# A change to a kernel

A Trainium2 kernel in raw Bass. Each change is traced through the code before it is run; then its result is given, and at the end why.

## The inputs

From the reference program:

~~~python
D_MODEL = 2048
BATCH = 1
SEQ = 256
DEPTH = 2
CHUNK = 64
EPS = 1e-6
M_HEADS = 8
M_DV = D_MODEL // 2 // M_HEADS
M_DK = M_DV // 2
M_CONV = 4
G_HEADS = 4
G_DV = D_MODEL // 2 // G_HEADS
G_DK = G_DV // 2
G_RANK = 16
G_TAU = 16.0
S5_GROUP = 16
S5_GROUPS = D_MODEL // S5_GROUP
S5_STATE = 64
D_FF = ((8 * D_MODEL) // 3 + 127) // 128 * 128
FFN_CONV = 3
M_QK = M_HEADS * M_DK
M_V = M_HEADS * M_DV
G_QK = G_HEADS * G_DK
G_V = G_HEADS * G_DV
SPLITS = (M_QK, M_QK, M_V, M_V, M_HEADS, M_HEADS, G_QK, G_QK, G_V, G_V, G_RANK)
SPLIT_IDX = tuple(np.cumsum(SPLITS)[:-1].tolist())
IN_WIDTH = sum(SPLITS)
MIX_WIDTH = M_V + G_V
N_EVEN = (DEPTH + 1) // 2
N_ODD = DEPTH // 2
kernel_name = "hybrid_mlstm_gla_s5_streaming_encoder"
~~~

The reference program's inputs, by name, type and shape:

~~~text
x: float32 [1, 256, 2048]
norm_mix: float32 [2, 2048]
norm_ffn: float32 [2, 2048]
ffn_w_up: float32 [2, 2048, 11008]
ffn_conv_w: float32 [2, 3, 11008]
ffn_conv_b: float32 [2, 11008]
ffn_w_down: float32 [2, 5504, 2048]
norm_final: float32 [2048]
w_in: float32 [1, 2048, 6176]
m_conv_w: float32 [1, 4, 1024]
m_conv_b: float32 [1, 1024]
m_b_igate: float32 [1, 8]
m_b_fgate: float32 [1, 8]
m_head_norm: float32 [1, 1024]
g_w_gate: float32 [1, 16, 512]
g_b_gate: float32 [1, 512]
g_head_norm: float32 [1, 1024]
w_out: float32 [1, 2048, 2048]
s5_lambda_re: float32 [1, 128, 64]
s5_lambda_im: float32 [1, 128, 64]
s5_log_dt: float32 [1, 128]
s5_b_re: float32 [1, 128, 64, 16]
s5_b_im: float32 [1, 128, 64, 16]
s5_c_re: float32 [1, 128, 16, 64]
s5_c_im: float32 [1, 128, 16, 64]
s5_d: float32 [1, 2048]
s5_w_glu: float32 [1, 2048, 2048]
s5_b_glu: float32 [1, 2048]
~~~

## The kernel

This version passes the check below. Parts that the changes do not touch are left out, as marked.

~~~python
import math
from contextlib import ExitStack, contextmanager
import concourse.bass as bass
from concourse import mybir
P = 128
D = 2048
L = 256
KT = D // P
FF = ((8 * D) // 3 + P - 1) // P * P
FT = FF // P
EPS = 1e-6
M_HEADS, M_DV, M_DK = 8, 128, 64
G_HEADS, G_DV, G_DK, G_RANK, G_TAU = 4, 256, 128, 16, 16.0
HEADS = M_HEADS + G_HEADS
G_ROW = 32
ROWS = G_ROW + HEADS
S5_P, S5_N = 16, 64
S5_G = D // S5_P
PAIRS = S5_G // 2
T5 = 4
# ... lines 21 to 27 stand in the diff
RING = 4
LEAD = 2
LEAD_DN = 3
DOWN_BLOCKS = [8, 7, 7, 7, 7, 7]
ROT_FREE = 19
XA = 8
IN_TILES = 49
B_IN, B_OUT = 0, 2 * IN_TILES
B_UP0 = B_OUT + 2 * KT
B_DN0 = B_UP0 + 4 * FT
B_GLU = B_DN0 + 6 * KT
B_UP1 = B_GLU + 2 * KT
B_DN1 = B_UP1 + 4 * FT
B_END = B_DN1 + 6 * KT
V_GROUPS, V_BLOCKS = 4, 8
Q_OUT = IN_TILES - KT
Q_UP0 = Q_OUT + KT
Q_DN0 = Q_UP0 + 2 * FT
Q_GLU = Q_DN0 + KT
Q_UP1 = Q_GLU + KT
Q_DN1 = Q_UP1 + 2 * FT
N_UP0 = Q_OUT - 1
N_GLU = N_UP0 + 2 * FT
N_UP1 = N_GLU + KT
COLS = {}
_at = 0
for _name, _n in (("g_mix0", KT), ("g_ffn0", KT), ("g_mix1", KT), ("g_ffn1", KT), ("g_final", KT),
                  ("up0", FT * 8), ("up1", FT * 8), ("mconv", 8 * 5), ("b_i", 1), ("b_f", 1),
                  ("b_g", G_HEADS), ("g_mhead", M_HEADS), ("g_ghead", 2 * G_HEADS), ("s5_d", KT),
                  ("b_glu", KT), ("gqk_scale", 2 * G_HEADS),
                  ("inv_dv", 1), ("eps_row", 1), ("one", 1), ("eps", 1)):
    COLS[_name] = _at
    _at += _n
NCOLS = _at
class Chain:
    def __init__(self, eng, sem):
        self.eng, self.sem, self.n, self.off = eng, sem, 0, 0
    def __call__(self, ins):
        self.n += 1
        ins.then_inc(self.sem, 1)
# ... lines 68 to 76 left out
def hybrid_encoder(nc, t, out):
    f32, f32r, i32, u32 = mybir.dt.float32, mybir.dt.float32r, mybir.dt.int32, mybir.dt.uint32
    ACT, ALU = mybir.ActivationFunctionType, mybir.AluOpType
    V, A, G, TE = nc.vector, nc.scalar, nc.gpsimd, nc.tensor
    MUL, ADD, SUB, MAX, MIN = ALU.mult, ALU.add, ALU.subtract, ALU.max, ALU.min
    ctx = ExitStack()
    with ctx:
        def sem(name):
            return ctx.enter_context(nc.semaphore(name))
# ... lines 86 to 112 left out
        ones = sb("ones", [P, P])
        strip = sb("strip", [P, 2 * HEADS - 1])
        ssq = sb("ssq", [P, L])
        root_t, rstd_t = sb("root_t", [P, L // P]), sb("rstd_t", [P, L // P])
        sqt = sb("sqt", [P, L])
        rstd = sb("rstd", [P, L])
# ... lines 119 to 133 left out
        hb_glu = sb("hb_glu", [P, KT])
# ... lines 135 to 161 left out
        with ExitStack() as phase:
            fin_pad = ph("fin_pad", [P, XA, 2, L])
            fin = ph("fin", [P, KT, L])
# ... lines 165 to 167 left out
        pb = psum[2:8]
        def col(name, j=0, n=P):
            return par[0:n, COLS[name] + j:COLS[name] + j + 1]
        ones_l = ones[:, 0:1].broadcast_to([P, L])
# ... lines 172 to 181 left out
        dd, rss, rr = rstd[0:M_HEADS, :], sqt_root[0:ROWS, :], ssq[0:ROWS, :]
# ... lines 183 to 195 left out
        rr5 = rstd[:, 0:C5]
        def tiles(x, k0, k1):
            return x[:, k0:k1, :].rearrange("p k (j c) -> p j k c", j=T5)
# ... lines 199 to 210 left out
        tile_read = sem("tile_read")
        low_done, conv_new = sem("low_done"), sem("conv_new")
        gate_new, glu_new = sem("gate_new"), sem("glu_new")
        consts_ready, masks_ready = sem("consts_ready"), sem("masks_ready")
        act_chain, dve_chain, pool_chain = sem("act_chain"), sem("dve_chain"), sem("pool_chain")
        ssq_ready, norm_sum, norm_root = sem("ssq_ready"), sem("norm_sum"), sem("norm_root")
        last_square = sem("last_square")
        norm_diag, norm_wide = sem("norm_diag"), sem("norm_wide")
        xh_new, xl_new = sem("xh_new"), sem("xl_new")
        poly_new = sem("poly_new")
        gains_in, gl_new, qk_scaled, sum_scaled = sem("gains_in"), sem("gl_new"), sem("qk_scaled"), sem("sum_scaled")
        tanh_done = sem("tanh_done")
        qk_tap = sem("qk_tap")
        scaled_new, tap_new = sem("scaled_new"), sem("tap_new")
        a_new, ah_new, al_new = sem("a_new"), sem("ah_new"), sem("al_new")
        fin_gain = sem("fin_gain")
        fin_new, out_sem = sem("fin_new"), sem("out_sem")
        s5_kt_new, s5_kt_turned = sem("s5_kt_new"), sem("s5_kt_turned")
        s5_p_out, x_free = sem("s5_p_out"), sem("x_free")
        s5_dt_new, s5_cq_new = sem("s5_dt_new"), sem("s5_cq_new")
        s5_b_new, s5_pt_new, s5_bd_new = sem("s5_b_new"), sem("s5_pt_new"), sem("s5_bd_new")
        bc_full = [sem("bc_full0"), sem("bc_full1")]
        s5_dma_p, s5_dma_t = sem("s5_dma_p"), sem("s5_dma_t")
        s5_dma_c = [sem("s5_dma_c0"), sem("s5_dma_c1")]
        rot_new, rot_whole, rot_out = sem("rot_new"), sem("rot_whole"), sem("rot_out")
        z_done, neg2_new, ln_done, lf_new = sem("z_done"), sem("neg2_new"), sem("ln_done"), sem("lf_new")
        rows_new, em_new, a_turned, a_t_new = sem("rows_new"), sem("em_new"), sem("a_turned"), sem("a_t_new")
        v_staged, v_copied = sem("v_staged"), sem("v_copied")
        gla_x, gla_e, gla_qk = sem("gla_x"), sem("gla_e"), sem("gla_qk")
        gla_mm, gla_copied = sem("gla_mm"), sem("gla_copied")
        nm_bc, xe_new, e_new, e_masked = sem("nm_bc"), sem("xe_new"), sem("e_new"), sem("e_masked")
        s_done, st_new, num_done, num_read = sem("s_done"), sem("st_new"), sem("num_done"), sem("num_read")
        rows_done, dd_new, root_rows = sem("rows_done"), sem("dd_new"), sem("root_rows")
        rr_new, rr_bc = sem("rr_new"), sem("rr_bc")
        mix_new, mixh_new, mixl_new = sem("mix_new"), sem("mixh_new"), sem("mixl_new")
        dd_square, gated_new = sem("dd_square"), sem("gated_new")
        us_new, u_out, uk_new = sem("us_new"), sem("u_out"), sem("uk_new")
        u_in = [sem(f"u_in{x}") for x in range(KT // 2)]
        p_full, c_full, t_full, rot_full = ([sem(f"{x}_full{s}") for s in range(SLOTS)] for x in ("p", "c", "t", "rot"))
# ... lines 250 to 255 stand in the diff
        def place(b0, n, j):
            return (b0 + j) % RING, (b0 + j) // RING + 1, n // RING
        def act_split(a, b0, n, i, js):
            for j in js:
                s, first, per = place(b0, n, j)
                a.wait_ge(raw_full[s], 16 * first + 16 * per * i)
                if b0 + j >= RING or not isinstance(i, int):
                    a.wait_ge(block_used, b0 + j - RING + 1 + n * i)
                A.activation(hi[:, s, :], raw[:, s, :], ACT.Copy).then_inc(hi_done, 1)
        def dve_split(v, b0, n, i, js):
            for j in js:
                s, _, _ = place(b0, n, j)
                v.wait_ge(hi_done, b0 + j + 1 + n * i)
                V.tensor_tensor(lo[:, s, :], raw[:, s, :], hi[:, s, :].bitcast(f32),
                                SUB).then_inc(lo_done, 1)
        def pe_tile(p, b0, n, i, j0, q, q_i, blocks, x2, ready, step=None):
            bank = acc[q % 2]
            if q >= 2 or not isinstance(q_i, int):
                p.wait_ge(tile_read, q - 1 + q_i)
            k, total = 0, sum(blocks)
            for m, nk in enumerate(blocks):
                s, _, _ = place(b0, n, j0 + m)
                p.wait_ge(lo_done, b0 + j0 + m + 1 + n * i)
                ready(k + nk)
                for x in range(nk):
                    w = slice(x * P, x * P + P)
                    if step is not None:
                        step(k)
                    if k == 0:
                        TE.matmul(bank[:, :], hi[:, s, w], x2(k)[:, :, :], start=True, stop=False)
                        last = TE.matmul(bank[:, L:], lo[:, s, w], x2(k)[:, 0, :], start=False, stop=False)
                    else:
                        TE.matmul(bank[:, L:], lo[:, s, w], x2(k)[:, 0, :], start=False, stop=False)
                        last = TE.matmul(bank[:, :], hi[:, s, w], x2(k)[:, :, :], start=False,
                                         stop=k == total - 1)
                    k += 1
                last.then_inc(block_used, 1)
        def low_half(a, q, used, **kw):
            a.wait_ge(block_used, used)
            A.activation(lowt[:, q % 2, :], acc[q % 2][:, L:], ACT.Copy, **kw).then_inc(low_done, 1)
# ... lines 296 to 309 left out
        def pe_norm(p, n):
            p.wait_ge(ssq_ready, n - 1)
            p.wait_ge(last_square, n - 1 if n < 3 else n - 2)
            for x in range(L // P):
                TE.matmul(pb[5][:, x:x + 1], ssq[:, x * P:(x + 1) * P], ones[:, 0:1], start=True, stop=False)
                last = TE.matmul(pb[5][:, x:x + 1], sqt_root[:, x * P:(x + 1) * P], ones[:, 0:1], start=False, stop=True)
            last.then_inc(norm_sum, 1)
        def pe_norm_wide(p, n):
            p.wait_ge(norm_diag, n if n < 3 else n - 1)
            TE.matmul(pb[5][:, L:], ones[:, :], rstd[:, :], start=True, stop=True).then_inc(norm_wide, 1)
        def act_norm(a, n):
            a.wait_ge(norm_sum, n)
            A.activation(root_t[:, :], pb[5][:, 0:L // P], ACT.Sqrt, bias=col("eps"),
# ... lines 323 to 329 left out
        def dve_diag(v, chain, n):
            v.wait_ge(norm_root, n)
            chain(V.reciprocal(rstd_t[:, :], root_t[:, :]))
            for x in range(L // P):
                last = V.tensor_scalar(rstd[:, x * P:(x + 1) * P], ident[:, :], rstd_t[:, x:x + 1], None, MUL)
            last.then_inc(norm_diag, 1)
        def dve_spread(v, n):
            v.wait_ge(norm_wide, n if n < 3 else n - 1)
# ... lines 338 to 342 left out
        def gain_high(a, layer, k, done, value):
            a.wait_ge(done, value)
            A.activation(xh_of(layer)[:, bass.ds(k, 1), :], h[:, bass.ds(k, 1), :], ACT.Copy,
# ... lines 346 to 353 left out
        def _(sp):
            sp.dma_start(par[:, 0:KT], t["par"][:, 0:KT]).then_inc(gains_in, 16)
            def load_x(q):
                sp.dma_start(h[:, 4 * q:4 * q + 4, :], t["x"][:, 4 * q:4 * q + 4, :]).then_inc(x_in[q], 16)
            load_x(0)
            sp.dma_start(lam[:, :, :], t["lam"]).then_inc(s5_in, 16)
            def fetch(b0, n, i, j, src, width):
                s, _, _ = place(b0, n, j)
                if b0 + j >= RING or not isinstance(i, int):
                    sp.wait_ge(lo_done, b0 + j - RING + 1 + n * i)
                sp.dma_start(raw[:, s, 0:width], src).then_inc(raw_full[s], 16)
            def fetch_columns(name, b0, blocks, base=0):
# ... lines 366 to 368 left out
                with sp.Fori(1, blocks // 4) as i:
# ... lines 370 to 373 left out
            def fetch_down(name, b0, before=None, start=0):
                w = t[name]
                def pair(i):
                    for m in range(2):
# ... lines 378 to 381 left out
                        for j, nk in enumerate(DOWN_BLOCKS):
# ... lines 383 to 388 left out
                with sp.Fori(start, KT // 2) as i:
                    pair(i)
            def load_bc(i, s):
                kt = 2 * i + s
                if isinstance(i, int):
                    sp.wait_ge(x_free, 1)
                else:
                    sp.wait_ge(s5_kt_new, kt - 1)
                    sp.wait_ge(s5_pt_new, kt - 1)
                for part, name in enumerate(("s5_b", "s5_c")):
                    sp.dma_start(bc_in[:, s, part, :, :, :].rearrange("p m a n -> p (m a n)"),
# ... lines 400 to 407 left out
            sp.dma_start(par[:, KT:], t["par"][:, KT:]).then_inc(params_in, 16)
            sp.dma_start(wg, t["g_w_gate"]).then_inc(gate_in, 16)
# ... lines 410 to 416 left out
            def load_u(x):
                sp.wait_ge(u_out, 16 * (x + 1))
                sp.dma_start(uu[:, x // 2, :, x % 2 * 2:x % 2 * 2 + 2, :].rearrange("p m k c -> p m (k c)"),
                             u_dram[x, :, :].rearrange("(m x) (j n) -> (x j) m n", m=4, j=T5)).then_inc(u_in[x], 16)
            def load_p(kt):
                s = kt % SLOTS
                sp.wait_ge(s5_dma_p, 32 * (kt + 1))
                if kt >= SLOTS:
                    sp.wait_ge(x_done, kt - SLOTS + 1)
                sp.dma_start(p_op[:, s, :, :].rearrange("p x n -> p (x n)"), s5_p[kt, :, :]).then_inc(p_full[s], 16)
            def load_rot(kt):
                s = kt % SLOTS
                if kt >= SLOTS:
                    sp.wait_ge(xo_new, kt - SLOTS + 1)
                sp.dma_start(rot[:, s, :, :, :].rearrange("p a m c -> p a (m c)"),
                             s5_rot[kt, :, :, :]).then_inc(rot_full[s], 16)
            def load_t(kt):
                s = kt % SLOTS
                sp.wait_ge(s5_dma_t, 16 * (kt + 1))
                if kt >= SLOTS:
                    sp.wait_ge(y_done, kt - SLOTS + 1)
                sp.dma_start(t_op[:, s, :, :], s5_t[kt, :, :].rearrange("(m x) (j n) -> (x j) m n", m=4, j=T5)
                             ).then_inc(t_full[s], 16)
            def load_c(kt):
                s = kt % SLOTS
                sp.wait_ge(s5_dma_c[kt % 2], 16 * (kt // 2 + 1))
                if kt >= SLOTS:
                    sp.wait_ge(y_done, kt - SLOTS + 1)
                sp.dma_start(c_op[:, s, :, :].rearrange("p x n -> p (x n)"), s5_c[kt, :, :]).then_inc(c_full[s], 16)
            def freed(groups):
                sp.wait_ge(block_used, B_GLU - len(DOWN_BLOCKS) + groups)
            freed(1)
            load_u(0)
            load_u(1)
            freed(3)
            for kt in range(SLOTS):
                load_p(kt)
                load_rot(kt)
            for kt in range(SLOTS):
                load_t(kt)
                load_c(kt)
                load_u(kt + 2)
            load_u(6)
            load_u(7)
            for kt in range(SLOTS, SLOTS + 3):
                load_p(kt)
            for kt in range(SLOTS, KT):
                if kt + 3 < KT:
                    load_p(kt + 3)
                load_rot(kt)
                load_t(kt)
                load_c(kt)
                if kt in (8, 11):
                    fetch(B_GLU, 4, 0, kt // 3, w[kt // 3, :, :], BW)
            with sp.Fori(1, KT // 2) as i:
                for j in range(4):
                    fetch(B_GLU, 4, i, j, w[4 * i + j, :, :], BW)
            fetch_columns("up1", B_UP1, 4 * FT)
            fetch_down("down1", B_DN1)
# ... lines 476 to 482 stand in the diff
            chain(G.memset(ident[:, :], 0.0))
            chain(G.affine_select(out=ident[:, :], in_=ident[:, :], compare_op=ALU.not_equal, fill=1.0,
                                  base=0, pattern=[[-1, P]], channel_multiplier=1))
            chain(G.memset(strip[:, :], 0.0))
            chain(G.memset(strip[:, HEADS - 1:HEADS], 1.0))
            G.memset(ones[:, :], 1.0).then_inc(consts_ready, 1)
            chain(G.memset(steps[:, :, :, :, :], 0.0))
            for j in range(T5):
                G.memset(steps[:, j, :, :, j], 1.0)
            LN2 = (0.693359375, -2.12194440e-4)
            MAGIC = 1.5 * 2.0 ** 23
            g.wait_ge(s5_in, 16)
            chain(G.tensor_scalar(z(0), lam[:, 2, :], -87.3, 88.0, MAX, MIN))
            chain(G.tensor_scalar(z(1), z(0), 1.0 / math.log(2.0), MAGIC, MUL, ADD))
            chain(G.tensor_scalar(z(1), z(1), MAGIC, None, SUB))
            for part in LN2:
                chain(G.tensor_scalar(z(12), z(1), -part, None, MUL))
                chain(G.tensor_tensor(z(0), z(0), z(12), ADD))
            chain(G.tensor_scalar(z(2), z(0), 1.0 / 8, 1.0, MUL, ADD))
            for k in range(7, 0, -1):
                chain(G.tensor_tensor(z(2), z(2), z(0), MUL))
                ins = G.tensor_scalar(z(2), z(2), 1.0 / k, 1.0, MUL, ADD)
                if k > 1:
                    chain(ins)
                else:
                    ins.then_inc(poly_new, 1)
            chain(G.memset(masks[:, :, :], 0.0))
            n = P // 2
            for m in range(7):
                v = masks[:, m, :].rearrange("p (j w) -> p j w", w=2 * n)
                chain(G.memset(v[:, :, n:], 1.0))
                chain(G.affine_select(out=v, in_=v, compare_op=ALU.is_ge, fill=0.0, base=0,
                                      pattern=[[-2 * n, P // (2 * n)], [0, 2 * n]], channel_multiplier=1))
                ins = G.affine_select(out=v, in_=v, compare_op=ALU.is_ge, fill=0.0, base=n - 1,
                                      pattern=[[2 * n, P // (2 * n)], [0, 2 * n]], channel_multiplier=-1)
                chain(ins) if m < 6 else ins.then_inc(masks_ready, 1)
                n //= 2
            chain(G.memset(rtmp[:, 0, 0:S5_P], 0.0))
            for x in range(P // S5_P):
# ... lines 522 to 557 left out
            def gla_exponents(m):
# ... lines 559 to 563 left out
                mid = b[:, :, 0, n - 1:n].broadcast_to([P, G_HEADS * L // (2 * n), n])
# ... lines 565 to 605 left out
            chain(G.tensor_tensor(skip[:, :, :], rtmp[:, 0, 0:S5_P].unsqueeze(1).broadcast_to([P, KT, S5_P]),
                                  par[:, COLS["s5_d"]:COLS["s5_d"] + KT].unsqueeze(2).broadcast_to([P, KT, S5_P]),
# ... lines 608 to 614 left out
            def turns(n, m0, m1):
# ... lines 616 to 618 left out
                gr, gi = (rho[:, 0, part, pr].unsqueeze(2).broadcast_to([P, m1 - m0, n]) for part in range(2))
# ... lines 620 to 636 left out
            for part, x in enumerate((rot_c, rot_s)):
# ... lines 638 to 670 left out
            def input_powers(kt):
# ... lines 672 to 678 left out
                fr, fi = (coef[:, part, pairs].unsqueeze(2).broadcast_to([P, 4, S5_P]) for part in range(2))
                for x, (b, f) in enumerate(((br, fr), (bi, fi), (br, fi), (bi, fr))):
# ... lines 681 to 685 left out
                for part in range(2):
                    for d in range(2):
                        ins = G.tensor_tensor(
                            pq_pt[:, d], bbar[:, s, :, d, :].unsqueeze(3).broadcast_to([P, 4, S5_P, T5]),
                            pow_in[:, pairs, :, (part + d) % 2].unsqueeze(2).broadcast_to([P, 4, S5_P, T5]), MUL)
                    chain(ins)
                    o = pt[:, s, :, part, :].rearrange("p m (c r) -> p m c r", c=S5_P)
                    ins = G.tensor_tensor(o, pq_pt[:, 0], pq_pt[:, 1], ADD if part else SUB)
                    if part == 0:
                        chain(ins)
                    else:
                        ins.then_inc(s5_pt_new, 1)
                        g.wait_ge(s5_pt_new, kt + 1)
            def tile_squares(kt):
                g.wait_ge(tile_read, Q_DN0 + 1 + kt)
                x = h[:, kt, :]
                chain(G.tensor_tensor(sqt[:, :], x, x, MUL))
                ins = G.tensor_tensor(ssq[:, :], ssq[:, :], sqt[:, :], ADD)
                if kt == KT - 1:
                    ins.then_inc(ssq_ready, 1)
                    g.wait_ge(ssq_ready, 2)
                else:
                    chain(ins)
            for kt in range(KT):
                input_powers(kt)
                if kt >= 1:
                    tile_squares(kt - 1)
            tile_squares(KT - 1)
            g.wait_ge(s5_dma_p, 32 * KT)
            for x in xo:
                chain(G.memset(x.rearrange("p z m c -> p (z m) c")[:, 0:3 * 4, 0], 0.0))
            for kt in range(KT):
                s, o = kt % SLOTS, kt % 2
                g.wait_ge(q_new, kt + 1)
                if kt >= 2:
                    g.wait_ge(y_done, kt - 1)
                for a in range(2):
                    ins = G.tensor_tensor(xo[o][:, 2 * a:2 * a + 2, :, 1:], qq[:, o, :, :, 0:C5 - 1],
                                          rot[:, s, a, :, 0:C5 - 1].unsqueeze(1).broadcast_to([P, 2, 4, C5 - 1]), MUL)
                chain(ins)
# ... lines 726 to 731 stand in the diff
            def x_high(q):
                for k in range(4 * q, 4 * q + 4):
                    gain_high(a, -1, k, x_in[q], 16)
            def x_square(q):
                A.activation(x_sq[:, q, :, :], h[:, 4 * q:4 * q + 4, :], ACT.Square).then_inc(sq_new, 1)
            a.wait_ge(consts_ready, 1)
            A.activation(sqt_root[:, 0:1], ones[:, 0:1], ACT.Copy)
            a.wait_ge(gains_in, 16)
            x_high(0)
            act_split(a, B_IN, 4, 0, range(1))
            x_high(1)
            x_high(2)
            act_split(a, B_IN, 4, 0, range(1, 2))
            x_high(3)
            act_split(a, B_IN, 4, 0, range(2, 3))
            x_square(0)
            act_split(a, B_IN, 4, 0, range(3, 4))
            x_square(1)
            act_split(a, B_IN + 4, 4, 0, range(1))
            x_square(2)
            act_split(a, B_IN + 4, 4, 0, range(1, 2))
            x_square(3)
            a.wait_ge(params_in, 16)
            def gqk_low(n):
                low_half(a, 1 + n, B_IN + 4 + 2 * n, scale=col("gqk_scale", n))
            gqk_low(0)
            act_split(a, B_IN + 4, 4, 0, range(2, 4))
            gqk_low(1)
            act_split(a, B_IN + 8, 4, 0, range(2))
            act_norm(a, 1)
            gqk_low(2)
            act_split(a, B_IN + 8, 4, 0, range(2, 4))
            gqk_low(3)
            act_split(a, B_IN + 12, 4, 0, range(2))
            gqk_low(4)
            act_split(a, B_IN + 12, 4, 0, range(2, 4))
            a.wait_ge(z_done, 1)
            for x in range(G_HEADS):
                ins = A.activation(xk[:, 1, x, :], pb[x // 2][:, (x % 2) * L:(x % 2) * L + L], ACT.Identity,
# ... lines 771 to 809 left out
            for i in range(8):
# ... lines 811 to 814 left out
                if i % 2 == 1:
                    g = i // 2
                    a.wait_ge(block_used, B_IN + 34 + V_BLOCKS * (g + 1))
                    A.activation(vals[:, 1, 4 * P * g:4 * P * (g + 1)], (pb[5] if g % 2 == 0 else acc[1])[:, :],
                                 ACT.Copy, scale=rstd_t[:, 1:2]).then_inc(v_copied, 1)
            def numerators(m):
                a.wait_ge(num_done, m + 1)
                if m < M_HEADS:
                    if m >= 1:
                        a.wait_ge(rows_done, m)
                    A.activation(nt[:, m, :], pb[4][:, 0:L], ACT.Copy)
                    A.activation(sq[:, 0:L], pb[4][:, 0:L], ACT.Square).then_inc(num_read, 1)
                else:
# ... lines 828 to 830 left out
                    A.activation(nt[:, x:x + 2, :], bank[:, :].rearrange("p (a b) -> p a b", a=2), ACT.Copy)
                    A.activation(tab[:, m % 2, :], bank[:, :], ACT.Square).then_inc(num_read, 1)
            for k in range(16):
# ... lines 834 to 844 left out
                if k == 15:
                    a.wait_ge(dd_new, 1)
                    A.activation(rss, rss, ACT.Sqrt, bias=col("eps_row", n=ROWS),
# ... lines 848 to 858 left out
            def mix_high(q):
                a.wait_ge(mix_new, 2 * q + 2)
                A.activation(ah[:, 4 * q:4 * q + 4, :], nt[:, 4 * q:4 * q + 4, :], ACT.Copy).then_inc(mixh_new, 1)
# ... lines 862 to 876 left out
            def ffn(b_up, b_dn, q_up, n, layer):
# ... lines 878 to 889 left out
                def high(i, to, at):
                    a.wait_ge(a_new, layer * FT + i + 1)
                    A.activation(to[:, bass.ds(i - at, 1), 0, :], th[:, 1:2, :], ACT.Copy).then_inc(ah_new, 1)
# ... lines 893 to 909 left out
                if layer == 0:
                    up_pair(1, aa, 0)
                    a.wait_ge(rot_new, 1)
                    A.activation(rot_c[:, :, 1:MID], rot_c[:, :, C5 - 1:MID:-1], ACT.Copy)
                    up_pair(2, aa, 0)
                    A.activation(rot_s[:, :, 1:MID], rot_s[:, :, C5 - 1:MID:-1], ACT.Copy,
                                 scale=-1.0).then_inc(rot_whole, 1)
                    a.wait_ge(rot_whole, 1)
                    with a.Fori(3, KT + 3) as i:
                        up_pair(i, aa, 0)
                        for part, x in enumerate((rot_c, rot_s)):
# ... lines 921 to 923 left out
                    a.wait_ge(rot_out, 32 * KT)
                    with a.Fori(ROT_FREE, FT - 1) as i:
                        up_pair(i, aa, 0)
                else:
                    with a.Fori(1, XA) as i:
                        up_pair(i, aa, 0)
                    with a.Fori(XA, XA + KT) as i:
                        up_pair(i, xx, XA)
                    with a.Fori(XA + KT, FT - 1) as i:
                        up_pair(i, aa, 0)
                up_pair(FT - 1, aa, 0, last=True)
                if layer == 0:
                    down_and_store(0, 0)
                    down_and_store(0, 1)
                    with a.Fori(1, KT // 2 - 1) as i:
                        down_and_store(i, 0)
                        down_and_store(i, 1)
                    down_and_store(KT // 2 - 1, 0)
                    down_and_store(KT // 2 - 1, 1)
                    gained(KT // 2 - 1, 1)
                    store_u(KT // 2 - 1)
                    a.wait_ge(norm_sum, 3)
                    A.activation(sqt_root[:, 0:C5], pb[5][:, 0:C5], ACT.Sqrt, bias=col("eps"),
                                 scale=1.0 / D).then_inc(norm_root, 1)
                    store_c(KT // 2 - 1, 1)
                    store_p_t(KT // 2 - 1, 1)
                else:
                    def final_gain(k):
                        a.wait_ge(tile_read, Q_DN1 + 1 + k)
                        A.activation(fin[:, bass.ds(k, 1), :], h[:, bass.ds(k, 1), :], ACT.Copy,
                                     scale=par[:, bass.ds(COLS["g_final"] + k, 1)]).then_inc(fin_gain, 1)
                    def down(i, m, end):
                        act_split(a, b_dn + LEAD_DN, 12, i, range(6 * m, 6 * m + 2))
                        if m == 1 or not (isinstance(i, int) and i == 0):
                            final_gain(2 * i + m - 1)
                        act_split(a, b_dn + LEAD_DN, 12, i, range(6 * m + 2, end))
                    down(0, 0, 6)
                    down(0, 1, 12)
                    with a.Fori(1, KT // 2 - 1) as i:
                        down(i, 0, 6)
# ... lines 964 to 969 stand in the diff
                a.wait_ge(s5_kt_new, kt + 1)
                a.dma_start(s5_c[kt, :, :], cp[:, s, :, :, :].rearrange("p a m n -> p (a m n)")
                            ).then_inc(s5_dma_c[s], 16)
            def gained(i, s):
                kt = 2 * i + s
                a.wait_ge(tile_read, Q_DN0 + 1 + kt)
                A.activation(us[:, :, bass.ds(kt, 1), :].squeeze(2),
                             h[:, bass.ds(kt, 1), :].squeeze(1).rearrange("p (c j) -> p j c", j=T5), ACT.Copy,
                             scale=par[:, bass.ds(COLS["g_mix1"] + kt, 1)]).then_inc(us_new, 1)
            def store_u(i):
                a.wait_ge(us_new, 2 * i + 2)
                if not (isinstance(i, int) and i == 0):
                    a.wait_ge(u_out, 16 * i)
                a.dma_start(u_dram[i, :, :].rearrange("p (j n) -> p j n", j=T5),
                            us[:, :, bass.ds(2 * i, 2), :].rearrange("p j k c -> p j (k c)")).then_inc(u_out, 16)
            def diagonal(i, s):
                kt = 2 * i + s
                a.wait_ge(s5_b_new, kt + 1)
                if not (isinstance(i, int) and i == 0):
                    a.wait_ge(s5_kt_turned, kt - 1)
                for two in range(2):
                    r = slice(S5_N * two, S5_N * (two + 1))
                    ins = A.activation(bd[r, s, :, :, S5_P * two:S5_P * (two + 1)], bbar[r, s, :, :, :], ACT.Copy)
                ins.then_inc(s5_bd_new, 1)
            def store_p_t(i, s):
                kt = 2 * i + s
                a.wait_ge(s5_kt_turned, kt + 1)
                if not (isinstance(i, int) and kt == 0):
                    a.wait_ge(s5_dma_p, 32 * kt)
                    a.wait_ge(s5_dma_t, 16 * kt)
                A.activation(pt_t.rearrange("p (w m n) -> p m w n", w=2, m=4),
                             pb[0][:, :].rearrange("p (m w n) -> p m w n", m=4, w=2), ACT.Copy)
                k = pb[2][:, 0:S5_P * T5].rearrange("p (c r) -> p c r", r=T5)
                for j in range(T5):
                    ins = A.activation(k_win[:, j, :, j:T5], k[:, :, 0:T5 - j], ACT.Copy)
                ins.then_inc(s5_p_out, 1)
                a.wait_ge(s5_p_out, kt + 1)
                half = 4 * S5_N
                for part in range(2):
                    a.dma_start(s5_p[kt, :, half * part:half * (part + 1)].rearrange("(w x) n -> x w n", w=2),
# ... lines 1010 to 1029 left out
            def steps_of(kt):
                if kt >= 2:
                    a.wait_ge(q_new, kt - 1)
                A.activation(rdat[:, kt % 2, :, 1:], r_step[:, 4 * kt:4 * kt + 4].unsqueeze(2).broadcast_to(
                    [P, 4, C5 - 1]), ACT.Copy).then_inc(r_new, 1)
# ... lines 1035 to 1039 left out
            def move_y(x):
                k0, k1 = Y_PARTS[x]
                a.wait_ge(yg_pair, k1 // 2)
                for m in range(4):
                    a.dma_start(ych[2 * S5_P * m:2 * S5_P * (m + 1), k0 // 4, :, k0 % 4:k0 % 4 + k1 - k0, :]
                                .rearrange("p j k c -> p j (k c)"),
                                yg[:, k0 // 4, m, k0 % 4:k0 % 4 + k1 - k0, :].rearrange("p k c -> p (k c)")
                                ).then_inc(ys_in[x], 16)
            def gelu_high(x):
                k0, k1 = Y_PARTS[x]
                a.wait_ge(ys_in[x], 64)
                A.activation(tiles(xh, k0, k1), ych[:, k0 // 4, :, k0 % 4:k0 % 4 + k1 - k0, :], ACT.Copy).then_inc(glh_new, 1)
            def gate(i, m):
                low_half(a, Q_GLU + m, B_GLU + 2 * m + 2 + 8 * i)
                a.wait_ge(tile_read, Q_GLU + 1 + m + 4 * i)
                A.activation(th[:, m % 2, :], sumt[:, (Q_GLU + m) % 2, :], ACT.Tanh, scale=0.5,
                             bias=hb_glu[:, bass.ds(4 * i + m, 1)]).then_inc(tanh_done, 1)
            a.wait_ge(x_zero, 1)
            steps_of(0)
            steps_of(1)
            for kt in range(KT + 2):
                if kt + 2 < KT:
                    steps_of(kt + 2)
                if kt >= 3 and kt % 2 == 1:
                    gelu((kt - 3) // 2)
                    if kt in (5, 9, 13, 15, 17):
                        move_y((5, 9, 13, 15, 17).index(kt))
                if kt == 10:
                    a.wait_ge(s5_dma_t, 16 * KT)
                    a.wait_ge(u_out, 8 * KT)
                    for x in range(2):
                        a.wait_ge(s5_dma_c[x], 8 * KT)
                if kt in (10, 14):
                    gelu_high((kt - 10) // 4)
                if kt == 15:
                    gelu_high(2)
                    act_split(a, B_GLU + LEAD, 8, 0, range(0, 2))
            gelu_high(3)
            gelu_high(4)
            gate(0, 0)
            def glu_tile(i, m):
                act_split(a, B_GLU + LEAD, 8, i, range(2 * m, 2 * m + 1))
                gain_high(a, 1, 4 * i + m - 1, glu_new, 4 * i + m)
                act_split(a, B_GLU + LEAD, 8, i, range(2 * m + 1, 2 * m + 2))
                gate(i, m)
            for m in range(1, 4):
                glu_tile(0, m)
            with a.Fori(1, KT // 4) as i:
                for m in range(4):
# ... lines 1089 to 1094 stand in the diff
            def x_low(k0, k1):
                for k in range(k0, k1):
                    gain_low(v, -1, k)
            x_low(0, 4)
            dve_split(v, B_IN, 4, 0, range(1))
            x_low(4, 12)
            dve_split(v, B_IN, 4, 0, range(1, 2))
            x_low(12, KT)
            dve_split(v, B_IN, 4, 0, range(2, 4))
            v.wait_ge(block_used, 2)
            V.tensor_scalar(rows[:, 0, :], acc[0][0:8, 0:L], 1.0, None, MUL)
            V.tensor_scalar(rows[:, 1, :], acc[0][32:40, 0:L], 1.0, None, MUL)
            V.tensor_scalar(glr, acc[0][64:80, 0:L], 1.0, None, MUL).then_inc(tile_read, 1)
            dve_split(v, B_IN + 4, 4, 0, range(1))
            v.wait_ge(poly_new, 1)
            chain(V.tensor_scalar(z(3).bitcast(i32), z(1), 127.0, None, ADD))
            chain(V.tensor_scalar(z(4).bitcast(i32), z(3).bitcast(i32), 23, None, ALU.logical_shift_left))
            chain(V.tensor_tensor(z(5), z(2), z(4), MUL))
            chain(V.tensor_tensor(z(16), lam[:, 0, :], lam[:, 0, :], MUL))
            chain(V.tensor_tensor(z(21), lam[:, 1, :], lam[:, 1, :], MUL))
            chain(V.tensor_tensor(z(16), z(16), z(21), ADD))
            V.reciprocal(z(17), z(16)).then_inc(s5_dt_new, 1)
            v.wait_ge(sq_new, 2)
            chain(V.tensor_tensor(x_sq[:, 0], x_sq[:, 0], x_sq[:, 1], ADD))
            dve_split(v, B_IN + 4, 4, 0, range(1, 2))
            def gqk_raw(n):
                v.wait_ge(low_done, 1 + n)
                V.scalar_tensor_tensor(gqk[:, n, :], acc[(1 + n) % 2][:, 0:L], col("gqk_scale", n),
                                       lowt[:, (1 + n) % 2, :], MUL, ADD).then_inc(tile_read, 1)
            def gqk_scaled(n0, n1):
                v.wait_ge(tile_read, 1 + n1)
                x = gqk[:, n0:n1, :]
                V.tensor_tensor(x, x, rw.unsqueeze(1).broadcast_to([P, n1 - n0, L]), MUL)
            v.wait_ge(params_in, 16)
            gqk_raw(0)
            v.wait_ge(sq_new, 3)
            chain(V.tensor_tensor(x_sq[:, 0], x_sq[:, 0], x_sq[:, 2], ADD))
            dve_split(v, B_IN + 4, 4, 0, range(2, 3))
            v.wait_ge(sq_new, 4)
# ... lines 1134 to 1228 left out
            def gla_copy(m):
# ... lines 1230 to 1239 left out
                for x in range(2):
                    ins = V.copy_predicated(at[:, 2 * x:2 * x + 2, 0::2, :],
                                            mask.unsqueeze(1).unsqueeze(1).broadcast_to([P, 2, 2, P]),
# ... lines 1243 to 1277 left out
            def mixed(x):
# ... lines 1279 to 1282 left out
                else:
                    r = pb[5 if x < 6 else 2][:, x % 2 * L:x % 2 * L + L].unsqueeze(1).broadcast_to([P, 2, L])
# ... lines 1285 to 1435 left out
            def output_products(i, s, part):
                kt = 2 * i + s
                cr, ci = bc_in[:, s, 1, :, 0, :], bc_in[:, s, 1, :, 1, :]
                for d, (x, y) in enumerate(((cr, 2 * part), (ci, 1 - part))):
                    last = V.tensor_tensor(
                        pq_cp[:, d], x.unsqueeze(3).broadcast_to([P, 4, S5_P, T5]),
                        powers[:, bass.ds(4 * kt, 4), 0:T5, y].unsqueeze(2).broadcast_to([P, 4, S5_P, T5]), MUL)
# ... lines 1443 to 1469 left out
            V.tensor_scalar(hb_glu[:, :], par[:, COLS["b_glu"]:COLS["b_glu"] + KT], 0.5, None, MUL)
# ... lines 1471 to 1473 left out
            def scaled(q, k0, k1):
                for x in range(2 * q + k0 // 2, 2 * q + k1 // 2):
                    v.wait_ge(u_in[x], 16)
                x = uu[:, q, :, k0:k1, :]
                V.tensor_tensor(x, x, rr5.unsqueeze(1).unsqueeze(1).broadcast_to([P, 4, k1 - k0, C5]),
                                MUL).then_inc(uk_new, 1)
            def rotate_in(kt):
# ... lines 1481 to 1486 left out
                for a, to in enumerate((by_cos[o], by_sin[o])):
                    ins = V.tensor_tensor(to, x, rot[:, s, a, :, :].unsqueeze(1).broadcast_to([P, 2, 4, C5]), MUL)
# ... lines 1489 to 1505 left out
            def gelu_low(x):
                k0, k1 = Y_PARTS[x]
                v.wait_ge(glh_new, x + 1)
                V.tensor_tensor(tiles(xl, k0, k1), ych[:, k0 // 4, :, k0 % 4:k0 % 4 + k1 - k0, :],
                                tiles(xh, k0, k1).bitcast(f32), SUB).then_inc(gll_new, 1)
# ... lines 1511 to 1551 left out
            for k0, k1 in OUT_PARTS:
                v.wait_ge(fin_gain, k1)
                x = fin[:, k0:k1, :]
                V.tensor_tensor(x, x, pb[5][:, L:].unsqueeze(1).broadcast_to([P, k1 - k0, L]), MUL).then_inc(fin_new, 1)
        @block.tensor
        def _(p):
# ... lines 1558 to 1583 left out
            def first_norm(k):
                if k == 10:
                    p.wait_ge(first_sum, 1)
                    for x in range(L // P):
                        last = TE.matmul(pb[5][:, x:x + 1], ssq[:, x * P:(x + 1) * P], ones[:, 0:1],
# ... lines 1589 to 1648 left out
            def scores(m):
# ... lines 1650 to 1656 left out
                TE.matmul(pb[s][:, 0:L], ident[0:HEADS, m:m + 1].broadcast_to([HEADS, P]), neg_m,
# ... lines 1658 to 1722 left out
            for x in range(4):
                bank = pb[(0, 1, 3, 4)[x]]
                for e in range(2):
                    m = 2 * x + e
                    last = TE.matmul(bank[:, e * L:(e + 1) * L], ident[0:M_HEADS, m:m + 1].broadcast_to([M_HEADS, P]),
                                     rr[0:M_HEADS, :], start=True, stop=True)
                last.then_inc(rr_bc, 1)
            for m in range(G_HEADS):
                last = TE.matmul(pb[5 if m < 2 else 2][:, m % 2 * L:m % 2 * L + L],
                                 ident[G_ROW:ROWS, G_ROW + m:G_ROW + m + 1].broadcast_to([HEADS, P]),
# ... lines 1733 to 1836 left out
                            last = TE.matmul(bank[r, cols[m]], c_op[r, s, 4 * part + m, :], xo[o][r, x, m, :],
                                             start=False, stop=x == 2, skip_group_check=True)
                last.then_inc(y_done, 1)
            chunk_states(0)
            chunk_states(1)
            p.wait_ge(s5_p_out, KT)
            chunk_states(2)
            for kt in range(3, KT + 1):
                if kt < KT:
                    chunk_states(kt)
                chunk_outputs(kt - 3)
            def glu_part(m, k0, k1):
                bank = acc[(Q_GLU + m) % 2]
                for k in range(k0, k1):
                    s, _, _ = place(B_GLU, 4, 2 * m + k // BT)
                    w = slice(k % BT * P, k % BT * P + P)
                    if k % BT == 0:
                        p.wait_ge(lo_done, B_GLU + 2 * m + k // BT + 1)
                    for x, (k_first, _) in enumerate(Y_PARTS):
                        if k == k_first:
                            p.wait_ge(gll_new, x + 1)
                    if k == 0:
                        TE.matmul(bank[:, :], hi[:, s, w], xx[:, k, :, :], start=True, stop=False)
                        last = TE.matmul(bank[:, L:], lo[:, s, w], xx[:, k, 0, :], start=False, stop=False)
                    else:
                        TE.matmul(bank[:, L:], lo[:, s, w], xx[:, k, 0, :], start=False, stop=False)
                        last = TE.matmul(bank[:, :], hi[:, s, w], xx[:, k, :, :], start=False, stop=k == KT - 1)
                return last
            p.wait_ge(q_new, KT - 1)
            glu_part(0, 0, 8).then_inc(block_used, 1)
            chunk_outputs(KT - 2)
            glu_part(0, 8, 12)
            p.wait_ge(q_new, KT)
            glu_part(1, 0, 6)
            chunk_outputs(KT - 1)
            glu_part(1, 6, 12)
            glu_part(0, 12, KT).then_inc(block_used, 1)
            glu_part(1, 12, KT).then_inc(block_used, 2)
            pairs_of_tiles(B_GLU, Q_GLU, KT // 2, xx_at, always, start=1)
# ... lines 1876 to 1881 stand in the diff
    w = w.reshape(k // (BT * P), BT, P, columns, P).transpose(3, 0, 2, 1, 4)
    return np.ascontiguousarray(w).reshape(columns * (k // (BT * P)), P, BW)
def _channels(x):
    import numpy as np
    return np.moveaxis(x.reshape(*x.shape[:-1], -1, P), -1, 0)
def lay_out(inp):
    import numpy as np
    f = {k: np.asarray(v) for k, v in inp.items()}
    z = np.float32
    arrays = {}
    arrays["x"] = _channels(f["x"][0].T.reshape(KT, P, L).transpose(0, 2, 1).reshape(KT * L, P)).reshape(P, KT, L)
    w = f["w_in"][0]
    at = np.cumsum([0, 512, 512, 1024, 1024, 8, 8, 512, 512, 1024, 1024, 16])
    mq, mk, mv, mo, mi, mf, gq, gk, gv, gg, glr = (w[:, at[n]:at[n + 1]] for n in range(11))
    gate = np.zeros((D, P), z)
    gate[:, 0:8], gate[:, 32:40], gate[:, 64:80] = mi, mf, glr
    wide = np.concatenate([mv, gv], 1).reshape(V_BLOCKS, 2, P, V_GROUPS, 4 * P).transpose(3, 0, 2, 1, 4)
    arrays["w_in"] = np.concatenate([_blocks(np.concatenate([gate, gq, gk, mq, mk], 1), 17),
                                     np.ascontiguousarray(wide).reshape(V_GROUPS * V_BLOCKS, P, BW),
                                     _blocks(np.concatenate([mo, gg], 1), KT)])
    arrays["w_out"] = _blocks(f["w_out"][0], KT)
    arrays["glu"] = _blocks(f["s5_w_glu"][0], KT)
    for n in range(2):
        up = f["ffn_w_up"][n].reshape(D, 2, FT, P).transpose(0, 2, 1, 3).reshape(D, 2 * FT * P)
        arrays[f"up{n}"] = _blocks(up, 2 * FT)
        down = f["ffn_w_down"][n].reshape(FT, P, KT, P).transpose(2, 1, 0, 3)
        arrays[f"down{n}"] = np.ascontiguousarray(down).reshape(KT, P, FT * P)
    par = np.zeros((P, NCOLS), z)
    def put(name, x):
        x = x.reshape(x.shape[0], -1)
        par[0:x.shape[0], COLS[name]:COLS[name] + x.shape[1]] = x
    for name, x in (("g_mix0", f["norm_mix"][0]), ("g_mix1", f["norm_mix"][1]), ("g_ffn0", f["norm_ffn"][0]),
                    ("g_ffn1", f["norm_ffn"][1]), ("g_final", f["norm_final"]), ("b_g", f["g_b_gate"][0]),
                    ("g_mhead", f["m_head_norm"][0]), ("g_ghead", f["g_head_norm"][0]), ("s5_d", f["s5_d"][0]),
                    ("b_glu", f["s5_b_glu"][0])):
        put(name, _channels(x))
    for n in range(2):
        taps = np.concatenate([f["ffn_conv_w"][n], f["ffn_conv_b"][n][None]])
        put(f"up{n}", taps.reshape(4, 2, FT, P).transpose(3, 2, 1, 0))
# ... lines 1921 to 1956 left out
~~~

## The check

Each version is built for the chip and then run in the instruction-level simulator with its race detector on. The run must end, and the outputs must be finite and agree with the reference within bounds. A version can fail by a data race, a semaphore race, a deadlock, NaN or inf, wrong values, a read of memory that it has not written, or a refusal by the build. The simulator fills memory that was never written with NaN and refuses most reads of bytes that still belong to an earlier tile. The race detector takes semaphore waits and drains, with what follows from them, as order. Queue order serves between TensorE's matmuls and transposes, except in the row-tile case below; on another engine it does not order a compute instruction's write after an earlier compute instruction's read, whatever the distance. It also counts as data races, when nothing orders them, two engines on one PSUM bank and 32-partition quadrant, reads included; two matmuls from different row tiles of one tiling mode into one bank and quadrant; and two Pool instructions in which different Q7 cores both read or both write the same 16 partitions, the cores being counted from each operand's start partition. A wait on an engine's compute instruction covers its earlier compute instructions. Most reads of SBUF or PSUM bytes last written under another tensor's name are refused, padding included.

## Change 1, to the kernel above

~~~diff
--- before.py
+++ after.py
@@ -21,7 +21,8 @@
 C5 = L // T5
 MID = C5 // 2
 SLOTS = 4
-OUT_PARTS = [(0, 4), (4, 8), (8, 12), (12, 14), (14, 16)]
+OUT_PARTS = [(0, 4), (4, 8), (8, 10), (10, 12)]
+OUT_POOL = [(12, 14), (14, 16)]
 Y_PARTS = [(0, 4), (4, 8), (8, 12), (12, 14), (14, 16)]
 BT = 8
 BW = BT * P
@@ -250,6 +251,7 @@
         x_zero = sem("x_zero")
         x_done, x_read, in_new = sem("x_done"), sem("x_read"), sem("in_new")
         r_new, q_new, xo_new = sem("r_new"), sem("q_new"), sem("xo_new")
+        rstd_kept, fin_pool, wide_twice = sem("rstd_kept"), sem("fin_pool"), sem("wide_twice")
         y_done, yg_pair = sem("y_done"), sem("yg_pair")
         ys_in = [sem(f"ys_in{x}") for x in range(len(Y_PARTS))]
         glh_new, gll_new = sem("glh_new"), sem("gll_new")
@@ -476,7 +478,7 @@
             for q, (k0, k1) in enumerate(OUT_PARTS):
                 sp.wait_ge(fin_new, q + 1)
                 sp.dma_start(out[:, k0:k1, :], fin[:, k0:k1, :]).then_inc(out_sem, 16)
-            sp.wait_ge(out_sem, 16 * len(OUT_PARTS))
+            sp.wait_ge(out_sem, 16 * (len(OUT_PARTS) + len(OUT_POOL)))
         @block.gpsimd
         def _(g):
             chain = Chain(g, pool_chain)
@@ -726,6 +728,11 @@
                 G.tensor_tensor(xo[o][:, 0, :, 1:], xo[o][:, 0, :, 1:], xo[o][:, 3, :, 1:], SUB).then_inc(xo_new, 1)
             pool_squares(g, chain, 4, 0, glu_new)
             pool_squares(g, chain, 5, Q_DN1)
+            g.wait_ge(rstd_kept, 1)
+            for k0, k1 in OUT_POOL:
+                g.wait_ge(fin_gain, k1)
+                x = fin[:, k0:k1, :]
+                G.tensor_tensor(x, x, rstd[:, :].unsqueeze(1).broadcast_to([P, k1 - k0, L]), MUL).then_inc(fin_pool, 1)
         @block.scalar
         def _(a):
             chain = Chain(a, act_chain)
@@ -964,6 +971,7 @@
                         down(i, 1, 12)
                     down(KT // 2 - 1, 0, 6)
                     down(KT // 2 - 1, 1, 12 - LEAD_DN)
+                    A.activation(hb_glu[0:1, 0:1], ones[0:1, 0:1], ACT.Sqrt)
                     final_gain(KT - 1)
             def store_c(i, s):
                 kt = 2 * i + s
@@ -1089,6 +1097,11 @@
                     glu_tile(i, m)
             ffn(B_UP1, B_DN1, Q_UP1, 4, 1)
             act_norm(a, 5)
+            a.wait_ge(wide_twice, 1)
+            A.activation(rstd[:, :], pb[4][:, 0:L], ACT.Copy).then_inc(rstd_kept, 1)
+            for q, (k0, k1) in enumerate(OUT_POOL):
+                a.wait_ge(fin_pool, q + 1)
+                a.dma_start(out[:, k0:k1, :], fin[:, k0:k1, :]).then_inc(out_sem, 16)
         @block.vector
         def _(v):
             chain = Chain(v, dve_chain)
@@ -1876,6 +1889,7 @@
             ffn(B_UP1, B_DN1, Q_UP1, Q_DN1, 4, 1)
             pe_norm(p, 5)
             pe_norm_wide(p, 5)
+            TE.matmul(pb[4][:, 0:L], ones[:, :], rstd[:, :], start=True, stop=True).then_inc(wide_twice, 1)
 def _blocks(w, columns):
     import numpy as np
     k, n = w.shape
~~~

### Trace

1. Inventory, in diff order.
- Constants: `OUT_PARTS` becomes four ranges covering k 0 to 11, and `OUT_POOL` covers 12 to 15.
- Semaphores `rstd_kept`, `fin_pool` and `wide_twice` are added.
- SP: the final wait becomes 16 * (4 + 2) = 96 on `out_sem`.
- Pool: after `pool_squares(g, chain, 5, Q_DN1)` it waits on `rstd_kept` and `fin_gain`, and multiplies fin[:, 12:14] and fin[:, 14:16] by `rstd`.
- ACT in `ffn`, layer 1: a one-element Sqrt from `ones` into `hb_glu[0:1, 0:1]`, before `final_gain(KT - 1)`.
- ACT tail: waits `wide_twice`, copies pb[4][:, 0:L] to `rstd`, then issues two output DMAs.
- PE tail: one more matmul into pb[4][:, 0:L].

2. Coverage of the output. `for k0, k1 in OUT_PARTS` on DVE now runs (0,4), (4,8), (8,10), (10,12), giving `fin_new` 1 to 4. The SP loop waits 1, 2, 3, 4 and stores the same ranges. Pool takes (12,14) and (14,16), giving `fin_pool` 1 and 2, and ACT stores them. Together the stores cover 0 to 15 once each, without overlap.

3. Does `fin_gain` reach 16? `down(0, 0, 6)` skips the gain because i is 0 and m is 0. `down(0, 1, 12)` does k = 0. A middle trip i = 3 does k = 5 and 6. Trip i = 7 does 13 and 14, and `final_gain(KT - 1)` does 15. That makes sixteen increments, all from ACT. Pool waits for 14, meaning k 0 to 13 are written, then for 16. The DVE waits are 4, 8, 10, 12. Each wait covers the range its instruction reads and overwrites in place.

4. Can the output semaphore be met early or by differing increments? Six DMAs add 16 each, for a total of 96, and the only printed wait is for 96. The Trainium skill's DMA page warns that intermediate values of a semaphore shared by DMAs in flight do not say which data landed. Here nothing waits on an intermediate value; only the full total satisfies SP. Two issuing queues therefore leave no ambiguity.

5. PE tail. `pe_norm_wide(p, 5)` waits `norm_diag >= 4`, since norm 3 makes no diagonal, then reads `ones` and `rstd`. The new matmul reads the same two operands with the same shapes, [P,P] and [P,L], both fp32, with 256 output columns filling half a 2 KiB bank. It follows that wait, so both halves of the diagonal are complete: `dve_diag` increments on its last instruction and that covers the first. `start=True, stop=True` makes it overwrite. The result per column is the rstd value broadcast to all 128 partitions, as in pb[5][:, L:].

6. Is pb[4] free at that moment? Its printed users are `numerators` (ACT reads pb[4][:, 0:L]), the `rr_bc` banks (0, 1, 3, 4), and possibly the S5 outputs in omitted lines. PE has waited on `norm_diag`, which DVE raises after `v.wait_ge(norm_root, n)`, raised by ACT's `act_norm(a, 5)`. Under the check, a wait on an engine's compute instruction covers its earlier compute instructions, so earlier ACT and DVE reads of pb[4] are behind the matmul. PE's own earlier writes are ordered by its queue. A user inside the omitted ffn lines would be behind the same chain, unless it came later, and the printed tails show none later.

7. Bank conflicts at the end. ACT reads pb[4] after `wide_twice`. DVE may at the same time read pb[5][:, L:]. These are psum[6] and psum[7], separate banks. Could the new matmul collide with DVE's reading? It writes psum[6], so no. Could ACT's `act_norm` read of pb[5] still run beside DVE's final read? `norm_root` to DVE to `norm_diag` to PE to `norm_wide` puts it earlier.

8. ACT overwrites `rstd` while something reads it? The readers of the diagonal are the two wide matmuls. `wide_twice` sits on the later one, and matmuls complete in program order, so both reads are done. The writer `dve_diag` is before them through `norm_diag`. The aliases `dd` and `rr5` belong to earlier phases. DVE's printed final multiplication takes the row from PSUM, not from `rstd`. This write-after-read holds on every schedule.

9. Pool operands. `rstd` and `fin` are SBUF, so no PSUM operand reaches Pool. The broadcast `[P, 2, 256]` with a zero step matches x = [P, 2, 256]. `g.wait_ge(rstd_kept, 1)` orders the ACT write before the read, and its increment is attached to the copy itself. Both operands and output start at partition 0, so each Q7 core stays on its own 16 partitions. The two Pool instructions touch disjoint columns of `fin`, and nothing changes `rstd` between them, so no wait is needed between the pair. Any contention between DVE and Pool for the shared port would cost time only.

10. The Sqrt warm-up on ACT. It writes `hb_glu[0:1, 0:1]`, whose last reader is the Tanh of `gate(0, 0)` with column 0 as bias. ACT's queue alone does not order a later write behind that read. After it, though, ACT waits on `glu_new` and later `tile_read`: a GLU tile is finished only with its tanh, published by `tanh_done`. The DVE lines consuming it are omitted, but `glu_new` values up to 16 and the many layer 1 `tile_read` waits follow from those results. The original DVE write of `hb_glu` precedes the bias reads. No GLU read follows the clobber, so the value 1.0 there harms nothing.

11. Is that instruction well formed? `ones` was filled before `consts_ready`, on which ACT waited first. Input and output are fp32 SBUF on partition 0. The bias is left at its default, a form already used with Square. Sqrt of 1 is finite. The Trainium skill says the compiler back end places table loads, so Copy after Sqrt is safe, Copy being in every set.

12. Progress and the output DMAs. ACT finishes `act_norm(a, 5)` before waiting `wide_twice`; PE needs only DVE, which needs that `norm_root`. Pool needs `rstd_kept` and gains already issued. ACT then waits `fin_pool` 1 and 2, each raised on the completed multiplication, before the DMA reads `fin`. No cycle appears. No SBUF tensor is added, and three semaphores are.

13. Weighing. No certain or possible fault was met. The riskiest access is ACT's overwrite of `rstd` after PE's two reads, closed by `a.wait_ge(wide_twice, 1)`; the next is the reuse of pb[4], closed by the `norm_root` to `norm_diag` chain. The residual doubt lies in omitted lines around `tanh_done` and the bank users. The forecast is a pass.

Verdict before the run: it passes the check (chance of passing: 87 in 100).

### Result

The version passed the check. It also gave the right result on a Trainium2 chip.

## Why change 1 passed

A near version failed with a data race:

~~~text
RaceCondition: Single-core race (core 0)
WRITE(root_t) without proper synchronization with prior op WRITE(root_t) which is Activation instruction #1725, but this WRITE is only synchronized with Activation instructions through #1724.
Prior Instruction I-4316 : ACT Activation out=[dt.float32@root_t_set:[[2, 1], [1, 1]]] in=[dt.float32@ones_set:[[128, 1], [1, 1]], 0, 1, 0] func=ActivationFunctionType.Sqrt 
Current Instruction I-4320 : ACT Activation wait:S[norm_sum]>=5 out=[dt.float32@root_t_set:[[2, 128], [1, 2]]] in=[dt.float32@bank7_set:[[512, 128], [1, 2]], dt.float32@par_set+873:[[874, 128], [1, 1]], 0.00048828125, 0] func=ActivationFunctionType.Sqrt  update:S[norm_root]++1
~~~

From that version to this one:

~~~diff
--- before.py
+++ after.py
@@ -252,5 +252,5 @@
         x_done, x_read, in_new = sem("x_done"), sem("x_read"), sem("in_new")
         r_new, q_new, xo_new = sem("r_new"), sem("q_new"), sem("xo_new")
-        rstd_kept, fin_pool = sem("rstd_kept"), sem("fin_pool")
+        rstd_kept, fin_pool, wide_twice = sem("rstd_kept"), sem("fin_pool"), sem("wide_twice")
         y_done, yg_pair = sem("y_done"), sem("yg_pair")
         ys_in = [sem(f"ys_in{x}") for x in range(len(Y_PARTS))]
@@ -972,5 +972,5 @@
                     down(KT // 2 - 1, 0, 6)
                     down(KT // 2 - 1, 1, 12 - LEAD_DN)
-                    A.activation(root_t[0:1, 0:1], ones[0:1, 0:1], ACT.Sqrt)
+                    A.activation(hb_glu[0:1, 0:1], ones[0:1, 0:1], ACT.Sqrt)
                     final_gain(KT - 1)
             def store_c(i, s):
@@ -1098,6 +1098,6 @@
             ffn(B_UP1, B_DN1, Q_UP1, 4, 1)
             act_norm(a, 5)
-            a.wait_ge(norm_wide, 4)
-            A.activation(rstd[:, :], pb[5][:, L:], ACT.Copy).then_inc(rstd_kept, 1)
+            a.wait_ge(wide_twice, 1)
+            A.activation(rstd[:, :], pb[4][:, 0:L], ACT.Copy).then_inc(rstd_kept, 1)
             for q, (k0, k1) in enumerate(OUT_POOL):
                 a.wait_ge(fin_pool, q + 1)
@@ -1890,4 +1890,5 @@
             pe_norm(p, 5)
             pe_norm_wide(p, 5)
+            TE.matmul(pb[4][:, 0:L], ones[:, :], rstd[:, :], start=True, stop=True).then_inc(wide_twice, 1)
 def _blocks(w, columns):
     import numpy as np
~~~

The easiest place to break was the added one-element Sqrt on ACT. In the near version it wrote `root_t[0:1, 0:1]`, and the next ACT write to that buffer was `act_norm(a, 5)`. The message names both: I-4316 and I-4320. I-4320 waits only on `norm_sum>=5`, which covers ACT through #1724, while the Sqrt is #1725. The deciding rule, from the message and the check, is that ACT's queue order does not order the two writes; a wait must cover the first.

The passing line writes `hb_glu[0:1, 0:1]`. The one printed reader of that element is the Tanh of `gate(0, 0)`, long before, and no printed line writes or reads `hb_glu` afterwards, so no later access needs ordering against the Sqrt.

A second place is the bank. The near version had ACT copy `pb[5][:, L:]` after `norm_wide`, while DVE's final multiplications read the same bank. By the check's bank rule that is likely a conflict too, and the PSUM page calls read against read on one bank and quadrant a collision; this was not run to a message. The passing version gives ACT its own copy through `TE.matmul(pb[4][:, 0:L], ...)` and `a.wait_ge(wide_twice, 1)`.

The trace in hindsight. The forecast was right. Step 10 decided it by following the Sqrt's target to its last reader and finding no later use; step 7 closed the bank question with pb[4] and pb[5] as psum[6] and psum[7], and step 8 closed the overwrite of `rstd`. Step 3 recounts correctly: 1 + 12 + 2 + 1 gains, sixteen. Step 10 rested on left-out lines for the consumers of `tanh_done` and for `glu_new` reaching 16; the printed `glu_tile` calls wait for at most 15. Step 6 rested on left-out users of pb[4]. Step 12 gave no count of semaphores. The pass settles these doubts for the check, and the chip run gave the right result.

To carry over. When a table warm-up activation is added, check the next write of its scratch target as well as the last read, since ACT queue order alone does not order two ACT writes for the race detector. When a second engine is given a PSUM result that another engine is reading, check that it reads a different bank or quadrant, or that the two reads are ordered.
